# A change to a kernel

A Trainium2 kernel in raw Bass for eight cores. Each change is traced through the code before it is run; then its result is given, and at the end why.

## The inputs

From the reference program:

~~~python
D_MODEL = 1024
BATCH = 8
SEQ = 2048
DEPTH = 1
MEM_TOKENS = 256
MLSTM_WIDTH = D_MODEL
MLSTM_HEADS = 4
MLSTM_HEAD_DIM = MLSTM_WIDTH // MLSTM_HEADS
MLSTM_CONV = 4
MLSTM_QKV_BLOCK = 4
MLSTM_CHUNK = 64
MOBA_WIDTH = D_MODEL // 2
MOBA_HEADS = 4
MOBA_HEAD_DIM = MOBA_WIDTH // MOBA_HEADS
MOBA_BLOCK = 256
MOBA_TOP_K = 3
MOBA_QUERY_GROUP = 32
MEM_WIDTH = D_MODEL // 2
MEM_HEADS = 4
MEM_HEAD_DIM = MEM_WIDTH // MEM_HEADS
MIX_WIDTH = MLSTM_WIDTH + MOBA_WIDTH + MEM_WIDTH
IN_SPLITS = (MLSTM_WIDTH, MLSTM_WIDTH, MOBA_WIDTH, MOBA_WIDTH, MOBA_WIDTH, MOBA_WIDTH, MEM_WIDTH, MEM_WIDTH)
IN_WIDTH = 2 * MLSTM_WIDTH + 4 * MOBA_WIDTH + 2 * MEM_WIDTH
ROPE_THETA = 10000.0
DEEPNORM_ALPHA = (2 * DEPTH) ** 0.25
DEEPNORM_BETA = (8 * DEPTH) ** -0.25
LN_EPS = 1e-5
def setup_inputs(seed: int = 0) -> dict:
    key = jax.random.key(seed)
    ks = jax.random.split(key, 20)
    f32 = jnp.float32
    nrm = lambda k, shp: jax.random.normal(k, shp, dtype=f32)
    x = nrm(ks[0], (BATCH, SEQ, D_MODEL))
    mem = nrm(ks[1], (BATCH, MEM_TOKENS, D_MODEL))
    positions = jnp.broadcast_to(jnp.arange(SEQ, dtype=jnp.int32)[None, :], (BATCH, SEQ))
    w_in = nrm(ks[2], (D_MODEL, IN_WIDTH)) * D_MODEL ** -0.5
    mlstm_conv_w = nrm(ks[3], (MLSTM_CONV, MLSTM_WIDTH)) * MLSTM_CONV ** -0.5
    mlstm_conv_b = 0.01 * nrm(ks[4], (MLSTM_WIDTH,))
    nblk = MLSTM_WIDTH // MLSTM_QKV_BLOCK
    bshape = (nblk, MLSTM_QKV_BLOCK, MLSTM_QKV_BLOCK)
    mlstm_wq = nrm(ks[5], bshape) * MLSTM_QKV_BLOCK ** -0.5
    mlstm_wk = nrm(ks[6], bshape) * MLSTM_QKV_BLOCK ** -0.5
    mlstm_wv = nrm(ks[7], bshape) * MLSTM_QKV_BLOCK ** -0.5
    mlstm_w_gates = nrm(ks[8], (3 * MLSTM_WIDTH, 2 * MLSTM_HEADS)) * (3 * MLSTM_WIDTH) ** -0.5
    b_i = 0.1 * nrm(ks[9], (MLSTM_HEADS,))
    b_f = jnp.linspace(3.0, 6.0, MLSTM_HEADS, dtype=f32) + 0.01 * nrm(ks[10], (MLSTM_HEADS,))
    mlstm_b_gates = jnp.concatenate([b_i, b_f])
    mlstm_norm_g = 1.0 + 0.02 * nrm(ks[11], (MLSTM_WIDTH,))
    mlstm_skip = 1.0 + 0.02 * nrm(ks[12], (MLSTM_WIDTH,))
    w_mem_kv = nrm(ks[13], (D_MODEL, 2 * MEM_WIDTH)) * D_MODEL ** -0.5
    w_out = nrm(ks[14], (MIX_WIDTH, D_MODEL)) * MIX_WIDTH ** -0.5 * DEEPNORM_BETA
    ln_g = 1.0 + 0.02 * nrm(ks[15], (D_MODEL,))
    ln_b = 0.02 * nrm(ks[16], (D_MODEL,))
    return {'x': x, 'mem': mem, 'positions': positions, 'w_in': w_in,
            'mlstm_conv_w': mlstm_conv_w, 'mlstm_conv_b': mlstm_conv_b,
            'mlstm_wq': mlstm_wq, 'mlstm_wk': mlstm_wk, 'mlstm_wv': mlstm_wv,
            'mlstm_w_gates': mlstm_w_gates, 'mlstm_b_gates': mlstm_b_gates,
            'mlstm_norm_g': mlstm_norm_g, 'mlstm_skip': mlstm_skip,
            'w_mem_kv': w_mem_kv, 'w_out': w_out, 'ln_g': ln_g, 'ln_b': ln_b}
~~~

## The kernel

This version passes the check below. Parts that the changes do not touch are left out, as marked.

~~~python
import numpy as np
from contextlib import ExitStack
import concourse.bass as bass
import concourse.mybir as mybir
from concourse.bass_utils import run_bass_kernel_spmd
F32 = mybir.dt.float32
BF16 = mybir.dt.bfloat16
I32 = mybir.dt.int32
AF = mybir.ActivationFunctionType
ALU = mybir.AluOpType
AX = mybir.AxisListType
P = 128
# ... lines 13 to 27 left out
    def inc(self, *label):
        self.n += 1
        if self.first:
            assert label not in self.at, (self.name, label)
            self.at[label] = self.n * self.step
        assert self.at[label] == self.n * self.step, (self.name, label)
        return self.sem, self.step
# ... lines 35 to 53 left out
    def is_full(self, key):
        return self.full[self.of[key]], self.nth[key]
    def is_free(self, key):
        return self.free[self.of[key]], self.nth[key]
# ... lines 58 to 65 left out
    def wait_ge(self, sem, value):
        if self.seen.get(sem.name, 0) < value:
            self.eng.wait_ge(sem, value)
            self.seen[sem.name] = value
# ... lines 70 to 75 left out
    for c, it in main:
# ... lines 77 to 83 left out
def make_plan():
    MM = 0.2147
    plan = []
    wl = [("xm", 0, 0), ("xm", 1, 0), ("k", 0, 0), ("v", 0, 0)]
    for j in range(4):
        wl += [("zm", 0, j), ("zm", 1, j)]
        if j < 3:
            wl += [("xm", 0, j + 1), ("xm", 1, j + 1), ("k", 0, j + 1), ("v", 0, j + 1)]
    wl += [("km", 0, 0), ("vm", 0, 0), ("q", 0, 0), ("qc", 0, 0)]
    for T in range(4):
        wl += [("za", 0, T), ("zc", 0, T)] + ([("q", 0, T + 1), ("qc", 0, T + 1)] if T < 3 else [])
    last = {"xm": 8, "zm": 8, "vm": 2}
    def tile(kind, c, j):
        n = 2 * MM * (0.5 if kind == "km" else 1.0)
        ev = [(n, ("pj", kind, c, j, s)) for s in range(4)]
        if c % 4 == min(4, last.get(kind, 4)) - 1:
            g = wl.index((kind, c // 4, j))
            if g + 3 < len(wl):
                ev.append((0, ("ldw", g + 3)))
# ... lines 103 to 107 left out
    def xm_conv(j):
        ev = [(0, ("halo", j))] if j else []
        for c in range(9):
            if c < 8:
                ev += tile("xm", c, j)
# ... lines 113 to 124 left out
        for kind, c in (("v", 0), ("k", 1), ("v", 1)):
# ... lines 126 to 131 left out
    plan += [e for _, e in [(0, ("trv", 0, k)) for k in range(4)] + xm_conv(0) + [(0, ("tra", 0)), (0, ("G",))] + gates(0)]
    N = [(i, h) for i in range(16) for h in range(4)]
    for j in range(4):
        main = []
        for n in range(16):
# ... lines 137 to 149 left out
            if j:
                if n == 1:
                    main.append((0, ("st1", j - 1)))
                if 2 <= n < 6:
                    main.append((0, ("hn", j - 1, n - 2)))
# ... lines 155 to 157 left out
                if 3 <= n < 7:
                    main.append((0.5, ("tr", j - 1, n - 3)))
# ... lines 160 to 162 left out
        for c in range(8):
            fill += tile("zm", c, j)
            if j < 3 and c % 2 == 1:
                fill.append((0, ("trv", j + 1, c // 2)))
        fill.append((0, ("ldx", j + 2)))
        if j < 3:
            fill += xm_conv(j + 1) + [(0, ("tra", j + 1))] + gates(j + 1)
        else:
            fill += tiles("km", 0) + tiles("vm", 0) + tiles("q", 0) + tiles("qc", 0)
# ... lines 172 to 181 left out
    for idx, it in enumerate(items):
# ... lines 183 to 193 left out
    for T in range(4):
        plan += [e for _, e in tiles("za", T) + tiles("zc", T)] + [("ldx", 4 + T + 2)] * (T < 2)
# ... lines 196 to 198 left out
        if T == 0:
            main += [(0, ("st1", 3)), (0, ("st2", 3)), (0, ("hn", 3, 0))]
            extra = [[(0.5, ("tr", 3, h))] + ([(0, ("hn", 3, h + 1))] if h < 3 else []) for h in range(4)]
            extra[3] += [(0, ("spill", 3)), (0, ("ldln",)), (0, ("ldwo",)), (0, ("kmb",)), (0, ("ldcat", 0))]
# ... lines 203 to 238 left out
                        o2.append(sel[k // step])
                o = o2
            fill += o
        if T < 3:
            fill += tiles("qc", T + 1)
        plan += weave(main, fill)
    plan.append(("ldr",))
    for i in range(12, 16):
        plan += [e for _, e in osl(i)]
    plan.append(("ln2", 15))
    return plan, wl, items, heads
def build_nc(counts):
    nc = bass.Bass("TRN2", target_bir_lowering=False)
    def din(name, shape, dt=F32):
        return nc.dram_tensor(name, list(shape), dt, kind="ExternalInput").ap()
    xT_d = din("xT", [DM, NT])
    x_d = din("x", [NT, DM])
    memT_d = din("memT", [DM, 256])
    pos_d = din("pos", [1, NT], I32)
    w_in_d = din("w_in", [DM, INW])
    w_kv_d = din("w_kv", [DM, 1024])
    w_out_d = din("w_out", [2048, DM])
    convw_d = din("convw", [P, 8, 4])
    convb_d = din("convb", [P, 8])
    wq_d = din("wq_bd", [P, 8, P])
    wk_d = din("wk_bd", [P, 8, P])
    wv_d = din("wv_bd", [P, 8, P])
    wg_d = din("wg", [P, 24, 8])
    wqT_d = din("wqT_bd", [P, 8, P])
    wkT_d = din("wkT_bd", [P, 8, P])
    wvT_d = din("wvT_bd", [P, 8, P])
    bg_d = din("bg", [1, 8])
    ng_d = din("normg", [P, 8])
    sk_d = din("skip", [P, 8])
    lng_d = din("ln_g", [1, DM])
    lnb_d = din("ln_b", [1, DM])
    invf_d = din("invf", [P, 1])
# ... lines 276 to 281 stand in the diff
    xT_v = xT_d.rearrange("(kc p) t -> p kc t", p=P)
    memT_v = memT_d.rearrange("(kc p) t -> p kc t", p=P)
    PLAN, WL, ITEMS, HEADS = make_plan()
    W_COL = {"xm": 0, "zm": 1024, "q": 2048, "k": 2560, "v": 3072, "za": 3584, "qc": 4096, "zc": 4608}
    with ExitStack() as es:
        ARENA_BYTES = 206 * 1024 - 4800
        arena = es.enter_context(nc.sbuf_tensor("arena", [P, ARENA_BYTES // 2], BF16))
        ps = [es.enter_context(nc.psum_tensor("ps%d" % k, [P, 512], F32)) for k in range(8)]
        def view(off, shape, dt=BF16):
            esz = 2 if dt == BF16 else 4
            n = 1
            for s_ in shape[1:]:
                n *= s_
            nbytes = n * esz
            assert off % 4 == 0 and off + nbytes <= ARENA_BYTES, (off, nbytes)
            ap = arena[0:shape[0], off // 2: (off + nbytes) // 2]
            if dt != BF16:
                ap = ap.bitcast(dt)
            if len(shape) == 3:
                ap = ap.rearrange("p (a b) -> p a b", a=shape[1])
            elif len(shape) == 4:
                ap = ap.rearrange("p (a b c) -> p a b c", a=shape[1], b=shape[2])
            return ap
        def sb(name, shape, dt):
            return es.enter_context(nc.sbuf_tensor(name, shape, dt))
        ident = sb("ident", [P, P], BF16)
        onesb = sb("onesb", [P, P], BF16)
        ones32 = sb("ones32", [P, P], F32)
        U32 = sb("U32", [P, P], F32)
        triT = sb("triT", [P, P], BF16)
        triAB = sb("triAB", [P, 512], BF16)
        esel = sb("esel", [8, 8, P], BF16)
        one1 = sb("one1", [P, 1], F32)
        eps1 = sb("eps1", [P, 1], F32)
        bgrow = sb("bg_s", [P, 8], F32)
        invf = sb("invf_s", [P, 1], F32)
        convw = sb("convw_s", [P, 8, 4], F32)
# ... lines 319 to 326 left out
        WR = [view(32768 + 8192 * s_, [P, 8, 512]) for s_ in range(3)]
        X = [view(57344 + 8192 * s_, [P, 8, 512]) for s_ in range(2)]
# ... lines 329 to 348 left out
        SM = view(188720, [P, 2, P])
        WQB, WKB, WVB = [view(189232 + 2048 * s_, [P, 8, P]) for s_ in range(3)]
        DIAG = view(195376, [P, 8, 4, P])
        o = 203568
        GB = view(o, [P, 8, 16])
        WX = [view(o + 256 + 256 * s_, [P, 64], F32) for s_ in range(2)]
        GT = view(o + 768, [P, 64], F32)
        GI = view(o + 1024, [P, 4, 8], F32)
        LF = view(o + 1152, [P, 16], F32)
        ST6 = view(o + 1216, [P, 16, 6], F32)
        MV = [view(o + 1600 + 128 * s_, [P, 16, 2], F32) for s_ in range(2)]
        V2, RSTD, NMR = [view(o + 1856 + 64 * s_, [P, 16], F32) for s_ in range(3)]
        MEMT = view(83968, [P, 8, 256])
        KMT = view(88064, [P, 4, 256])
        VM = view(90112, [P, 2, 512])
        QA = [view(100448, [P, 4, 512]), view(92208, [P, 4, 512])]
        QC = view(104544, [P, 4, 512])
        WO = view(108640, [P, 16, 1024])
        XROW = [view(141408, [P, DM], F32), view(145504, [P, DM], F32), view(0, [P, DM], F32), view(4096, [P, DM], F32)]
        LNG, LNB = view(96304, [P, DM], F32), view(149600, [P, DM], F32)
        T2 = view(192816, [P, 2, 512], F32)
        GSB = view(157872, [P, 16, 8], F32)
        TOP8 = view(158384, [P, 16, 8], F32)
        SELB = view(158896, [P, 16, 8])
        ST4 = view(159152, [P, 2, 12], F32)
        MV4 = view(159248, [P, 2, 2], F32)
        SC4 = view(159264, [P, 2, 4], F32)
        CATHI = view(159920, [P, 2, 8 * 512])
        CATHI = [CATHI[:, s_, :].rearrange("p (c t) -> p c t", c=8) for s_ in range(2)]
        E = view(176304, [P, 4, 512])
        ESUM = view(180400, [P, 2, 512], F32)
        RDEN = view(184496, [P, 2, 512], F32)
        OSB = view(188720, [P, 2, 512], F32)
        CATA = [view(196912, [P, 8, 512])] * 3 + [view(73728, [P, 8, 512])]
        SELT = [view(83968, [8, 4, 512]), view(153776, [8, 4, 512])]
        def sig(name, step=1):
            return Sig(nc, es, counts, name, step)
# ... lines 386 to 391 stand in the diff
        d_bd, d_bdT = sig("d_bd", 16), sig("d_bdT", 16)
        d_mem, d_wo, d_ln = sig("d_mem", 16), sig("d_wo", 16), sig("d_ln", 16)
        d_cats, d_catl = sig("d_cats", 16), [sig("d_catl%d" % k, 16) for k in range(2)]
        d_xr = [sig("d_xr%d" % k, 16) for k in range(4)]
        d_y = [sig("d_y%d" % k, 16) for k in range(4)]
        consts, pads, dw = sig("consts"), sig("pads"), sig("dw")
        trig_v, trig_a = sig("trig_v"), sig("trig_a")
        rot = sig("rot")
        halo = sig("halo")
        glog, gvec, wx = sig("glog"), sig("gvec"), sig("wx")
        cbf, skipx = sig("cbf"), sig("skipx")
        st, stat_v, stat_a = sig("st"), sig("stat_v"), sig("stat_a")
        hn, tgd, outm = sig("hn"), sig("tgd"), sig("outm")
        km, top, gscore = sig("km"), sig("top"), sig("gscore")
        pv, esum = sig("pv"), sig("esum")
        rdn, gated = sig("rdn"), sig("gated")
        lnv, lna = sig("lnv"), sig("lna")
# ... lines 409 to 414 stand in the diff
        def xslot(kind, j):
            n = j if kind in ("xm", "zm", "k", "v") else 4 + j
            return n, n % 2
        def by_act(kind, c):
            return c % 4 != 3 if kind == "xm" else kind in ("qc", "v", "vm") or (kind == "km" and c % 2 == 1)
        def item_head(idx):
            kind, T, h = ITEMS[idx][0:3]
            return 8 * T + h + (0 if kind == "m" else 4)
        def by_pe(g):
            return g % 8 < 4 or g < 8
        def row_slot(i):
            return i % 2 if i < 14 else i - 12
        def tot_slot(i, h):
            return (4 * i + h) % 20
        def uses(ev):
            kind, a = ev[0], ev[1:]
            if kind == "pj":
                return [a[0:3]] if a[3] == 0 else [], [a[0:3]] if a[3] == 3 else []
            if kind == "gate":
                return [("gate", a[0])] if a[1] == 0 else [], [("gate", a[0])] if a[1] == 3 else []
            if kind == "O":
                return [ev[0:3]] if a[2] == 0 else [], [ev[0:3]] if a[2] == 3 else []
            if kind == "D":
                both = [ev + (0,), ev + (1,)]
                return both, both
            if kind == "sc":
                return [("s", a[0])], [("s", a[0])]
            if kind == "pv":
                g = item_head(a[0])
                own = [("o", g)] + ([("den", g)] if by_pe(g) else [])
                return own if a[0] == HEADS[g][0] else [], own if a[0] == HEADS[g][-1] else []
            if kind == "den":
                return ([], []) if by_pe(a[0]) else ([ev], [ev])
            if kind in ("conv", "G", "cum", "U", "S", "num", "tr", "sg", "sT"):
                return [ev], [ev]
            return [], []
        BANK, ended, going = {}, [-8 + b for b in range(8)], set()
        for n, ev in enumerate(PLAN):
            begins, ends = uses(ev)
            for u in begins:
                BANK[u] = min((b for b in range(8) if b not in going), key=lambda b: ended[b])
                going.add(BANK[u])
            for u in ends:
                going.remove(BANK[u])
                ended[BANK[u]] = n + 0.1 * ends.index(u)
        LAST_M = {T: max(k for k, it in enumerate(ITEMS) if it[0] == "m" and it[1] == T) for T in range(4)}
        LAST_I = {T: max(k for k, it in enumerate(ITEMS) if it[1] == T) for T in range(4)}
        with nc.Block() as block:
            @block.tensor
            def _(pe):
                w = Waits(pe)
                def acquire(b, key):
                    prev = bank.turn(b, key)
                    if prev is not None:
                        w.wait_ge(*bank.is_free(prev))
                def project(kind, c, j, s):
                    key = (kind, c, j)
                    b = BANK[key]
                    g, sl = wslot(kind, c, j)
# ... lines 474 to 486 stand in the diff
                        if kind == "v":
                            mm = pe.matmul(ps[b][:], X[j % 2][:, kc, sl128[c]], WR[sl][:, kc, :], start=kc == 0, stop=kc == 7)
                        elif kind == "km":
                            mm = pe.matmul(ps[b][:, 0:256], WR[sl][:, kc, cs], MEMT[:, kc, :], start=kc == 0, stop=kc == 7)
                        elif kind == "vm":
                            mm = pe.matmul(ps[b][:], MEMT[:, kc, cs], WR[sl][:, kc, :], start=kc == 0, stop=kc == 7)
                        else:
                            mm = pe.matmul(ps[b][:], WR[sl][:, kc, cs], X[xslot(kind, j)[1]][:, kc, :], start=kc == 0, stop=kc == 7)
                    if s == 3:
                        mm.then_inc(*bank.filled(key))
                def conv(c, j):
                    b = BANK["conv", c, j]
                    w.wait_ge(*dw[c])
                    w.wait_ge(*(halo[j] if j else pads["xm"]))
                    w.wait_ge(*bank.is_free(("xm", c, j)))
                    acquire(b, ("conv", c, j))
                    for tap in range(4):
                        mm = pe.matmul(ps[b][:], DIAG[:, c, tap, :], XM[j % 2][:, c, tap:tap + 512], start=tap == 0, stop=tap == 3)
                    mm.then_inc(*bank.filled(("conv", c, j)))
                def gate_weights():
                    w.wait_ge(*d_bdT["wg"])
                    b = BANK["G",]
                    acquire(b, ("G",))
                    for c in range(8):
                        pe.matmul(ps[b][:, 16 * c:16 * c + 8], WT32[0][:, c, :], WG32[:, c, :], start=True, stop=False)
                        pe.matmul(ps[b][:, 16 * c:16 * c + 8], WT32[1][:, c, :], WG32[:, 8 + c, :], start=False, stop=True)
                        mm = pe.matmul(ps[b][:, 16 * c + 8:16 * c + 16], WT32[2][:, c, :], WG32[:, 16 + c, :], start=True, stop=True)
                    mm.then_inc(*bank.filled(("G",)))
                def gate(j, ci):
                    b = BANK["gate", j]
                    if ci == 0:
                        w.wait_ge(*bank.is_free(("G",)))
                        for c in range(8):
                            w.wait_ge(*bank.is_free(("conv", c, j)))
                        acquire(b, ("gate", j))
                    for c in range(8):
# ... lines 523 to 577 left out
                def transposes(j, h):
                    w.wait_ge(*consts["last"])
                    b = BANK["tr", j, h]
                    acquire(b, ("tr", j, h))
                    pT = ps[b][:].bitcast(BF16)
                    for ci in range(4):
                        w.wait_ge(*hn[j, h, ci])
                        for ec in range(2):
                            mm = pe.transpose(pT[:, ci * 256 + ec * P:ci * 256 + (ec + 1) * P], HN[:, ci, ec * P:(ec + 1) * P], ident[:])
                    mm.then_inc(*bank.filled(("tr", j, h)))
                def scores(idx):
# ... lines 589 to 592 left out
                    if kind == "m":
                        w.wait_ge(*bank.is_free(("km", h, 0)))
                        w.wait_ge(*bank.is_free(("qc", h, T)))
# ... lines 596 to 619 left out
                def values(idx):
# ... lines 621 to 640 left out
                            mm.then_inc(*bank.filled(("den", g)))
                    if kind == "m":
                        w.wait_ge(*bank.is_free(("vm", half, 0)))
                        mm = pe.matmul(ps[bo][:], VM[:, half, h * P:(h + 1) * P], e, start=first, stop=last)
                    elif kind == "w":
                        w.wait_ge(*bank.is_free(("v", (2 * n + half) % 4, (2 * n + half) // 4)))
                        mm = pe.matmul(ps[bo][:], VA[:, 2 * n + half, h * P:(h + 1) * P], e, start=first, stop=False)
                    else:
                        w.wait_ge(*bank.is_free(("v", 3, n // 2)))
                        for hf in range(2):
                            mm = pe.matmul(ps[bo][:, 256:512], VA[:, 2 * n + hf, h * P:(h + 1) * P], e[:, hf * 256:(hf + 1) * 256], start=False, stop=hf == 1)
                    mm.then_inc(*(bank.filled(("o", g)) if last else pv.inc(idx)))
                def denominator(g):
                    if not by_pe(g):
                        b = BANK["den", g]
                        acquire(b, ("den", g))
                        w.wait_ge(*esum[HEADS[g][-1]])
                        pe.matmul(ps[b][:], ones32[:], ESUM[:, g % 2, :], start=True, stop=True).then_inc(*bank.filled(("den", g)))
                def sel_gate(T):
                    b = BANK["sg", T]
                    acquire(b, ("sg", T))
                    w.wait_ge(*km["mean"])
                    for h in range(4):
                        w.wait_ge(*rot["q", h, T])
                        for q4 in range(4):
                            mm = pe.matmul(ps[b][:, (4 * h + q4) * 8:(4 * h + q4 + 1) * 8], QA[T % 2][:, h, sl128[q4]], kmb[:, h, :], start=True, stop=True)
                    mm.then_inc(*bank.filled(("sg", T)))
                def sel_turn(T, h):
                    b = BANK["sT", T, h]
                    acquire(b, ("sT", T, h))
                    w.wait_ge(*gscore["pen", T])
                    for q4 in range(4):
                        mm = pe.transpose(ps[b][:].bitcast(BF16)[0:8, sl128[q4]], SELB[:, 4 * h + q4, :], ident[:])
                    mm.then_inc(*bank.filled(("sT", T, h)))
                def output(i, half, s):
                    T = i // 4
# ... lines 677 to 683 stand in the diff
                        src = CATA[T][:, kc, sl128[i % 4]] if kc < 8 else CATHI[T % 2][:, kc - 8, sl128[i % 4]]
                        mm = pe.matmul(ps[b][:], src, WO[:, kc, half * 512:(half + 1) * 512], start=kc == 0, stop=kc == 15)
                    if s == 3:
                        mm.then_inc(*bank.filled(("O", i, half)))
                for ev in PLAN:
                    kind, a = ev[0], ev[1:]
                    if kind == "pj":
                        project(*a)
                    elif kind == "conv":
                        conv(*a)
                    elif kind == "G":
                        gate_weights()
                    elif kind == "gate":
                        gate(*a)
                    elif kind == "cum":
                        cumulate(*a)
                    elif kind == "U":
                        unit(*a)
                    elif kind == "S":
                        m_scores(*a)
                    elif kind == "D":
                        m_delta(*a)
                    elif kind == "num":
                        m_num(*a)
                    elif kind == "tr":
                        transposes(*a)
                    elif kind == "sc":
                        scores(*a)
                    elif kind == "pv":
                        values(*a)
                    elif kind == "den":
                        denominator(*a)
                    elif kind == "sg":
                        sel_gate(*a)
                    elif kind == "sT":
                        sel_turn(*a)
# ... lines 720 to 722 left out
            def _(act):
                w = Waits(act)
                def evacuate(kind, c, j):
                    key = (kind, c, j)
                    src = ps[BANK[key]]
                    if kind in ("zm", "za", "zc"):
                        w.wait_ge(*bank.is_full(key))
                        if kind == "zm":
                            dst = CATM[j % 2][:, c, :]
                            if j >= 2:
                                w.wait_ge(*d_cats[j - 2])
                        else:
                            dst = CATHI[j % 2][:, c + (4 if kind == "zc" else 0), :]
# ... lines 736 to 742 left out
                    elif by_act(kind, c):
                        w.wait_ge(*bank.is_full(key))
                        if kind == "xm":
# ... lines 746 to 750 left out
                        elif kind == "qc":
                            dst, src_ = QC[:, c, :], src[:]
                            if j == 0:
                                w.wait_ge(*bank.is_free(("tr", 2, 3)))
                            else:
                                w.wait_ge(*bank.is_full(("s", LAST_M[j - 1])))
                        elif kind == "km":
# ... lines 758 to 761 left out
                def conv(c, j):
                    w.wait_ge(*bank.is_full(("conv", c, j)))
                    w.wait_ge(*d_small["skip"])
                    if j >= 2:
                        w.wait_ge(*bank.is_free(("tr", j - 2, 3)))
# ... lines 767 to 816 left out
                def stat_root(j):
# ... lines 818 to 820 left out
                    if j:
                        w.wait_ge(*hn[j - 1, 3, 3])
                    act.activation(out=RSTD, in_=V2, func=AF.Exp, scale=-0.5).then_inc(*stat_a.inc("rstd", j))
                def normalise(j, h):
                    w.wait_ge(*stat_v["nmr", j])
                    prev = (j, h - 1) if h else (j - 1, 3)
                    if prev[0] >= 0:
                        w.wait_ge(*bank.is_full(("tr",) + prev))
                    for ci in range(4):
                        n = 4 * ci + h
                        act.activation(out=HN[:, ci, :], in_=TOT[:, tot_slot(4 * j + ci, h), 0:256], func=AF.Identity, scale=RSTD[:, n:n + 1], bias=NMR[:, n:n + 1]).then_inc(*hn.inc(j, h, ci))
# ... lines 832 to 856 left out
                def sel_turn(T, h):
                    w.wait_ge(*bank.is_full(("sT", T, h)))
                    if T == 2:
                        w.wait_ge(*bank.is_full(("vm", 1, 0)))
# ... lines 861 to 868 left out
                for ev in PLAN:
                    kind, a = ev[0], ev[1:]
                    if kind == "pj" and a[3] == 3:
# ... lines 872 to 874 left out
                    elif kind == "tra":
# ... lines 876 to 888 left out
                    elif kind == "hn":
# ... lines 890 to 901 left out
            def _(dve):
# ... lines 903 to 930 left out
                def evacuate(kind, c, j):
# ... lines 932 to 945 left out
                    elif kind in ("xm", "km") and not by_act(kind, c):
                        w.wait_ge(*bank.is_full(key))
                        if kind == "xm":
# ... lines 949 to 953 left out
                def carry(j):
                    for c in range(8):
                        w.wait_ge(*bank.is_free(("xm", c, j - 1)))
                    if j >= 2:
                        w.wait_ge(*bank.is_full(("conv", 7, j - 2)))
                    dve.tensor_copy(XM[j % 2][:, :, 0:3], XM[(j - 1) % 2][:, :, 512:515]).then_inc(*halo.inc(j))
# ... lines 960 to 1036 left out
                def stat_mean(j):
                    w.wait_ge(*stat_a["rstd", j])
                    if j:
                        w.wait_ge(*hn[j - 1, 3, 3])
                    dve.scalar_tensor_tensor(NMR, MV[j % 2][:, :, 0], -1.0, RSTD, ALU.mult, ALU.mult).then_inc(*stat_v.inc("nmr", j))
                def transposes(j, h):
                    pT = ps[BANK["tr", j, h]][:].bitcast(BF16).rearrange("p (ci ec t) -> p ci ec t", ci=4, ec=2)
                    w.wait_ge(*bank.is_full(("tr", j, h)))
                    w.wait_ge(*skipx[j, h, 1])
                    for ec in range(2):
# ... lines 1047 to 1052 left out
                        stt.then_inc(*(tgd.inc(j, h) if ec == 0 else bank.freed(("tr", j, h))))
                def block_sums(j):
                    for h in range(4):
                        w.wait_ge(*rot["k", h, j])
                        dve.tensor_reduce(km32[:, h, 2 * j:2 * j + 2], KA[:, h, 512 * j:512 * j + 512].rearrange("p (n k) -> p n k", n=2), AX.X, ALU.add).then_inc(*km.inc("sum", h, j))
                def block_means():
                    w.wait_ge(*km["sum", 3, 3])
                    dve.tensor_scalar(kmb[:], km32[:], 1.0 / 256.0, None, ALU.mult).then_inc(*km.inc("mean"))
# ... lines 1061 to 1079 left out
                def denominator(g):
# ... lines 1081 to 1084 left out
                    w.wait_ge(*bank.is_free(("zc", hh, T) if hh < 4 else ("za", hh - 4, T)))
# ... lines 1086 to 1133 left out
                for ev in PLAN:
# ... lines 1135 to 1137 left out
                    elif kind == "pj" and a[3] == 3:
                        evacuate(*a[0:3])
                    elif kind == "halo":
# ... lines 1141 to 1154 left out
                        m_stats(*a)
                    elif kind == "st1":
                        stat_square(*a)
                    elif kind == "st2":
                        stat_mean(*a)
                    elif kind == "tr":
                        transposes(*a)
                    elif kind == "kmr":
                        block_sums(*a)
                    elif kind == "kmb":
                        block_means()
                    elif kind == "pv":
                        values(*a)
                    elif kind == "den":
                        denominator(*a)
                    elif kind == "sg":
                        sel_gate(*a)
                    elif kind == "smax":
                        sel_max(*a)
                    elif kind == "spen":
                        sel_penalty(*a)
                    elif kind == "O" and a[2] == 3:
                        output(*a[0:2])
                    elif kind == "ln1":
                        row_stats(*a)
                    elif kind == "ln2":
                        row_scale(*a)
            @block.gpsimd
            def _(pool):
                w = Waits(pool)
                def load(s, label, dst, src):
                    pool.dma_start(out=dst, in_=src).then_inc(*s.inc(*label))
                def band(t, pattern, base, op=ALU.is_ge):
                    pool.affine_select(out=t, in_=t, pattern=pattern, compare_op=op, fill=0.0, base=base, channel_multiplier=-1).then_inc(*consts.inc(consts.n))
                def load_weights(g):
                    kind, part, j = WL[g]
# ... lines 1191 to 1196 stand in the diff
                        src = w_in_v[:, :, W_COL[kind] + 512 * part:W_COL[kind] + 512 * part + 512]
# ... lines 1198 to 1205 stand in the diff
                    load(d_pos, (j,), POS, pos_d[:, 512 * j:512 * j + 512].partition_broadcast(P))
                def rotate(kind, c, j):
                    key = (kind, c, j)
                    w.wait_ge(*bank.is_free(key))
                    if kind == "k":
                        dst = KA[:, c, 512 * j:512 * j + 512]
                    else:
                        dst = QA[j % 2][:, c, :]
                        if j == 0:
                            w.wait_ge(*bank.is_free(("tr", 2, 3)))
                        elif j == 1:
                            w.wait_ge(*bank.is_full(("U", 15, 5)))
                        else:
                            w.wait_ge(*bank.is_full(("s", LAST_I[j - 2])))
                    pool.tensor_tensor(dst, RT1, RT2, ALU.add).then_inc(*rot.inc(*key))
                def m_copy(i, h):
                    w.wait_ge(*bank.is_free(("D", i, h, 0)))
                    w.wait_ge(*bank.is_free(("D", i, h, 1)))
                    w.wait_ge(*bank.is_full(("num", i, h)))
                    pool.tensor_copy(CBF[:, h, :, 0:257], C32[:, h, :, 0:257]).then_inc(*cbf.inc(i, h))
                def gated_out(j, h):
                    for ec in range(2):
                        c = 2 * h + ec
                        w.wait_ge(*(tgd[j, h] if ec == 0 else bank.is_free(("tr", j, h))))
                        w.wait_ge(*bank.is_free(("zm", c, j)))
                        pool.tensor_tensor(CATM[j % 2][:, c, :], TG[:, ec, :], CATM[j % 2][:, c, :], ALU.mult).then_inc(*outm.inc(j, h, ec))
                load(d_x[0], ("lo",), X[0][:, 0:4, :], xT_v[:, 0:4, 0:512])
                load(d_w0[0], ("w",), WR[0][:, :, 0:P], w_in_v[:, :, 0:P])
                load(d_x[0], (0,), X[0][:, 4:8, :], xT_v[:, 4:8, 0:512])
                for c in range(1, 4):
                    load(d_w0[c], ("w",), WR[0][:, :, c * P:(c + 1) * P], w_in_v[:, :, c * P:(c + 1) * P])
                pool.memset(ident[:], 1.0).then_inc(*consts.inc("one", "ident"))
                w.wait_ge(*consts["one", "ident"])
                pool.affine_select(out=ident[:], in_=ident[:], pattern=[[1, P]], compare_op=ALU.is_equal, fill=0.0, base=0, channel_multiplier=-1).then_inc(*consts.inc("ident"))
                pool.memset(XM[0][:, :, 0:3], 0.0).then_inc(*pads.inc("xm"))
                load_weights(1)
                load_pos(0)
                load(d_bd, ("q",), WQB[:], wq_d)
                load(d_bd, ("k",), WKB[:], wk_d)
                load(d_bd, ("v",), WVB[:], wv_d)
                load_weights(2)
                load_x(1)
                for t in (onesb, ones32, one1, U32, triT, triAB, esel):
                    pool.memset(t[:], 1.0).then_inc(*consts.inc("one", t.name))
                pool.memset(eps1[:], LN_EPS).then_inc(*consts.inc("eps"))
                w.wait_ge(*consts["eps"])
                band(U32[:], [[1, P]], 0)
                band(triT[:], [[1, P]], 0)
                band(triAB[:, 0:256], [[1, 256]], 0)
                band(triAB[:, 256:512], [[1, 256]], -128)
                band(esel[:], [[1, 8], [0, P]], 0, ALU.is_equal)
                pool.memset(negm[:], 0.0).then_inc(*consts.inc("neg"))
                w.wait_ge(*consts["neg"])
                pool.tensor_scalar(triAB[:], triAB[:], -1.0, 30000.0, ALU.add, ALU.mult).then_inc(*consts.inc("tri"))
                for j in range(4, 8):
                    pool.memset(negm[:].rearrange("p h (j r c) -> p h j r c", j=4, r=2)[:, :, j - 4, :, j:8], -1e30).then_inc(*(consts.inc("last") if j == 7 else consts.inc("neg", j)))
                pool.memset(C32, 0.0).then_inc(*pads.inc("C"))
                for s_ in range(2):
# ... lines 1264 to 1273 stand in the diff
                        rotate(*a[0:3])
                    elif kind == "cb":
                        m_copy(*a)
                    elif kind == "tr":
                        gated_out(*a)
                    elif kind == "ldm":
# ... lines 1280 to 1296 stand in the diff
                def load_trig(T):
                    w.wait_ge(*d_trs[3])
                    w.wait_ge(*bank.is_free(("q", 3, T - 1) if T else ("k", 3, 3)))
                    sp.dma_start(out=TRIG, in_=trig_d[T]).then_inc(*d_trl.inc(T))
                def spill_out(j):
                    w.wait_ge(*outm[j, 3, 1])
                    sp.dma_start(out=catm_d[j], in_=CATM[j % 2]).then_inc(*d_cats.inc(j))
                def load_out(T):
                    w.wait_ge(*d_cats[T])
                    if T == 0:
                        w.wait_ge(*hn[3, 3, 3])
                    elif T < 3:
                        w.wait_ge(*bank.is_full(("O", 4 * T - 1, 1)))
                    else:
                        w.wait_ge(*rot["q", 3, 3])
                    sp.dma_start(out=CATA[T], in_=catm_d[T]).then_inc(*d_catl[T // 3].inc(T))
                def store_row(i):
                    s_ = row_slot(i)
                    w.wait_ge(*lnv["y", i])
                    sp.dma_start(out=y_d[sl128[i], :], in_=XROW[s_]).then_inc(*d_y[s_].inc(i))
                    if i + 2 < 14:
                        w.wait_ge(*d_y[s_][i])
                        load_row(i + 2)
                small = [(invf, invf_d), (convw, convw_d), (convb, convb_d), (normg, ng_d), (bgrow, bg_d.partition_broadcast(P)), (skipv, sk_d)]
                for n, (dst, src) in enumerate(small):
                    sp.dma_start(out=dst[:], in_=src).then_inc(*(d_small.inc("skip") if n == 5 else d_small.inc(n)))
                w.wait_ge(*d_w[1][1])
                for n, (dst, src) in enumerate([(WT32[0], wqT_d), (WT32[1], wkT_d), (WT32[2], wvT_d), (WG32, wg_d)]):
# ... lines 1325 to 1331 stand in the diff
                    elif kind == "spill":
                        spill_out(*a)
                    elif kind == "ldcat":
                        load_out(*a)
                    elif kind == "ldln":
                        w.wait_ge(*hn[3, 3, 3])
                        w.wait_ge(*bank.is_full(("U", 15, 5)))
                        sp.dma_start(out=LNG, in_=lng_d.partition_broadcast(P)).then_inc(*d_ln.inc("g"))
                        sp.dma_start(out=LNB, in_=lnb_d.partition_broadcast(P)).then_inc(*d_ln.inc("b"))
                        load_row(0)
                        load_row(1)
                    elif kind == "ldr":
                        w.wait_ge(*bank.is_full(("s", LAST_I[3])))
                        load_row(14)
                        load_row(15)
                    elif kind == "ln2":
                        store_row(*a)
                for i in range(12, 16):
                    w.wait_ge(*d_y[row_slot(i)][i])
    return nc
def build():
    counts = {}
    build_nc(counts)
    return build_nc(counts)
def _prep_shared(inp):
    f = np.float32
    sh = {}
    sh["w_in"] = np.ascontiguousarray(inp["w_in"], dtype=f)
    sh["w_kv"] = np.ascontiguousarray(inp["w_mem_kv"], dtype=f)
    sh["w_out"] = np.ascontiguousarray(inp["w_out"], dtype=f)
    sh["convw"] = np.ascontiguousarray(np.asarray(inp["mlstm_conv_w"], dtype=f).T.reshape(8, P, 4).transpose(1, 0, 2))
    sh["convb"] = np.ascontiguousarray(np.asarray(inp["mlstm_conv_b"], dtype=f).reshape(8, P).T)
    def bd(w):
        w = np.asarray(w, dtype=f)
        full = np.zeros((8, P, P), dtype=f)
        for g in range(256):
            c, r = divmod(g * 4, P)
# ... lines 1369 to 1413 left out
~~~

## The check

Each version is built for the chip and then run in the instruction-level simulator with its race detector on. The run must end, and the outputs must be finite and agree with the reference within bounds. A version can fail by a data race, a semaphore race, a deadlock, NaN or inf, wrong values, a read of memory that it has not written, or a refusal by the build. The simulator fills memory that was never written with NaN and refuses most reads of bytes that still belong to an earlier tile.

## Change 1, to the kernel above

~~~diff
--- before.py
+++ after.py
@@ -276,6 +276,9 @@
     y_d = nc.dram_tensor("y", [NT, DM], F32, kind="ExternalOutput").ap()
     catm_d = nc.dram_tensor("catm_s", [4, P, 8, 512], BF16, kind="Internal").ap()
     trig_d = nc.dram_tensor("trig_s", [4, P, 1024], F32, kind="Internal").ap()
+    wb_d = nc.dram_tensor("wb_s", [10, P, 8, 512], BF16, kind="Internal").ap()
+    xb_d = nc.dram_tensor("xb_s", [4, P, 8, 512], BF16, kind="Internal").ap()
+    wob_d = nc.dram_tensor("wob_s", [P, 16, 1024], BF16, kind="Internal").ap()
     w_in_v = w_in_d.rearrange("(kc p) n -> p kc n", p=P)
     w_kv_v = w_kv_d.rearrange("(kc p) n -> p kc n", p=P)
     w_out_v = w_out_d.rearrange("(kc p) n -> p kc n", p=P)
@@ -386,6 +389,9 @@
         bank = Psum(nc, es, counts)
         d_small = sig("d_small", 16)
         d_w = [sig("d_w%d" % k, 16) for k in range(3)]
+        d_wb = [sig("d_wb%d" % k, 16) for k in range(3)]
+        d_ws, d_xs, d_wos = sig("d_ws", 16), sig("d_xs", 16), sig("d_wos", 16)
+        d_xb = [sig("d_xb%d" % k, 16) for k in range(2)]
         d_w0 = [sig("d_w0%d" % c, 16) for c in range(4)]
         d_x = [sig("d_x%d" % k, 16) for k in range(2)]
         d_pos, d_trs, d_trl = sig("d_pos", 16), sig("d_trs", 16), sig("d_trl", 16)
@@ -409,6 +415,9 @@
         sl128 = [slice(i * P, (i + 1) * P) for i in range(16)]
         TWO_PI = 2.0 * np.pi
         LN_S = float(np.log(SC256))
+        KEPT = [("xm", 0), ("xm", 1), ("zm", 0), ("zm", 1), ("k", 0), ("v", 0), ("q", 0), ("qc", 0), ("za", 0), ("zc", 0)]
+        def first_use(g):
+            return not any(WL[k][0:2] == WL[g][0:2] for k in range(g))
         def wslot(kind, c, j):
             g = WL.index((kind, c // 4, j))
             return g, g % 3
@@ -474,13 +483,15 @@
                     if s == 0:
                         if g == 0:
                             w.wait_ge(*d_w0[c]["w"])
+                        elif first_use(g):
+                            w.wait_ge(*d_w[sl][g])
                         else:
-                            w.wait_ge(*d_w[sl][g])
+                            w.wait_ge(*d_wb[sl][g])
                         if kind in ("km", "vm"):
                             w.wait_ge(*d_mem["mem"])
                         else:
                             n, xs = xslot(kind, j)
-                            w.wait_ge(*d_x[xs][n])
+                            w.wait_ge(*(d_x if n < 4 else d_xb)[xs][n])
                         acquire(b, key)
                     cs = slice(c % 4 * P, (c % 4 + 1) * P)
                     for kc in (2 * s, 2 * s + 1):
@@ -677,7 +688,7 @@
                     b = BANK["O", i, half]
                     if s == 0:
                         acquire(b, ("O", i, half))
-                        w.wait_ge(*d_wo[3])
+                        w.wait_ge(*d_wo["w"])
                         w.wait_ge(*d_catl[T // 3][T])
                         w.wait_ge(*gated["a", 8 * T + 7])
                     for kc in range(4 * s, 4 * s + 4):
@@ -1191,6 +1202,8 @@
                     if g >= 3:
                         k0, p0, j0 = WL[g - 3]
                         w.wait_ge(*bank.is_full((k0, 1 if k0 == "vm" else 4 * p0 + 3, j0)))
+                        if first_use(g - 3) and k0 not in ("km", "vm"):
+                            w.wait_ge(*d_ws[k0, p0])
                     if kind in ("km", "vm"):
                         src = w_kv_v[:, :, 0:512] if kind == "km" else w_kv_v[:, :, 512:1024]
                     else:
@@ -1198,8 +1211,9 @@
                     load(d_w[g % 3], (g,), WR[g % 3][:], src)
                 def load_x(n):
                     if n >= 2:
-                        w.wait_ge(*bank.is_full(("zm", 7, n - 2) if n < 6 else ("zc", 3, n - 6)))
-                    load(d_x[n % 2], (n,), X[n % 2][:], xT_v[:, :, 512 * (n % 4):512 * (n % 4) + 512])
+                        w.wait_ge(*bank.is_full(("zm", 7, n - 2)))
+                        w.wait_ge(*d_xs[n - 2])
+                    load(d_x[n % 2], (n,), X[n % 2][:], xT_v[:, :, 512 * n:512 * n + 512])
                 def load_pos(j):
                     if j:
                         w.wait_ge(*trig_v["c", j - 1])
@@ -1264,10 +1278,14 @@
                     pool.memset(VU[s_][:, :, 256:258], 1.0).then_inc(*(pads.inc("ones") if s_ else pads.inc("ones0")))
                 for ev in PLAN:
                     kind, a = ev[0], ev[1:]
-                    if kind == "ldw":
+                    if kind == "ldw" and first_use(a[0]):
                         load_weights(*a)
-                    elif kind == "ldx":
+                    elif kind == "ldx" and a[0] < 4:
                         load_x(*a)
+                    elif kind == "halo":
+                        load(d_wos, (a[0],), wob_d[:, 4 * a[0]:4 * a[0] + 4, :], w_out_v[:, 4 * a[0]:4 * a[0] + 4, :])
+                        if a[0] == 1:
+                            load(d_wos, (0,), wob_d[:, 0:4, :], w_out_v[:, 0:4, :])
                     elif kind == "tra" and a[0] < 3:
                         load_pos(a[0] + 1)
                     elif kind == "pj" and a[3] == 3 and a[0] in ("q", "k"):
@@ -1280,17 +1298,31 @@
                         w.wait_ge(*bank.is_full(("U", 11, 5)))
                         w.wait_ge(*halo[3])
                         load(d_mem, ("mem",), MEMT[:], memT_v)
-                    elif kind == "ldwo":
-                        w.wait_ge(*d_cats[3])
-                        w.wait_ge(*hn[3, 3, 3])
-                        w.wait_ge(*bank.is_free(("tr", 3, 3)))
-                        for q4 in range(4):
-                            load(d_wo, (q4,), WO[:, 4 * q4:4 * q4 + 4, :], w_out_v[:, 4 * q4:4 * q4 + 4, :])
             @block.sync
             def _(sp):
                 w = Waits(sp)
                 def load_row(i):
                     sp.dma_start(out=XROW[row_slot(i)], in_=x_d[sl128[i], :]).then_inc(*d_xr[row_slot(i)].inc(i))
+                def keep_weights(g):
+                    w.wait_ge(*(d_w0[3]["w"] if g == 0 else d_w[g % 3][g]))
+                    if g == 0:
+                        for c in range(3):
+                            w.wait_ge(*d_w0[c]["w"])
+                    sp.dma_start(out=wb_d[KEPT.index(WL[g][0:2])], in_=WR[g % 3][:]).then_inc(*d_ws.inc(*WL[g][0:2]))
+                def load_weights(g):
+                    k0, p0, j0 = WL[g - 3]
+                    w.wait_ge(*bank.is_full((k0, 1 if k0 == "vm" else 4 * p0 + 3, j0)))
+                    w.wait_ge(*d_ws[WL[g][0:2]])
+                    if first_use(g - 3) and k0 not in ("km", "vm"):
+                        w.wait_ge(*d_ws[k0, p0])
+                    sp.dma_start(out=WR[g % 3][:], in_=wb_d[KEPT.index(WL[g][0:2])]).then_inc(*d_wb[g % 3].inc(g))
+                def keep_x(n):
+                    w.wait_ge(*d_x[n % 2][n])
+                    sp.dma_start(out=xb_d[n], in_=X[n % 2][:]).then_inc(*d_xs.inc(n))
+                def load_x(n):
+                    w.wait_ge(*bank.is_full(("zm", 7, n - 2) if n < 6 else ("zc", 3, n - 6)))
+                    w.wait_ge(*d_xs[3])
+                    sp.dma_start(out=X[n % 2][:], in_=xb_d[n - 4]).then_inc(*d_xb[n % 2].inc(n))
                 def spill_trig(j):
                     w.wait_ge(*trig_a["c", j])
                     sp.dma_start(out=trig_d[j], in_=TRIG).then_inc(*d_trs.inc(j))
@@ -1325,7 +1357,23 @@
                     sp.dma_start(out=dst[:], in_=src).then_inc(*(d_bdT.inc("wg") if n == 3 else d_bdT.inc(n)))
                 for ev in PLAN:
                     kind, a = ev[0], ev[1:]
-                    if kind == "tra":
+                    if kind == "pj" and a[1] % 4 == 0 and a[3] == 3:
+                        g = wslot(*a[0:3])[0]
+                        if first_use(g) and a[0] not in ("km", "vm"):
+                            keep_weights(g)
+                        if a[0] == "xm" and a[1] == 0:
+                            keep_x(a[2])
+                    elif kind == "ldw" and not first_use(a[0]):
+                        load_weights(*a)
+                    elif kind == "ldx" and a[0] >= 4:
+                        load_x(*a)
+                    elif kind == "ldwo":
+                        w.wait_ge(*d_cats[3])
+                        w.wait_ge(*hn[3, 3, 3])
+                        w.wait_ge(*bank.is_free(("tr", 3, 3)))
+                        w.wait_ge(*d_wos[3])
+                        sp.dma_start(out=WO, in_=wob_d).then_inc(*d_wo.inc("w"))
+                    elif kind == "tra":
                         spill_trig(*a)
                     elif kind == "trl":
                         load_trig(*a)
~~~

### Trace

1. The diff, hunk by hunk.
 - Three Internal DRAM tensors appear: `wb_d` [10,P,8,512], `xb_d` [4,P,8,512] and `wob_d` [P,16,1024], all BF16.
 - New semaphores: `d_wb` (three, per WR slot), `d_ws`, `d_xs` and `d_wos` (one each), and `d_xb` (two, per X slot).
 - `first_use` selects which weight loads stay on Pool; `KEPT` gives the slice of `wb_d` for each spilled weight block.
 - PE waits on `d_wb` for repeated weights, on `d_xb` for n >= 4, and on `d_wo["w"]`.
 - Pool's `load_weights` and `load_x` gain waits on `d_ws` and `d_xs`.
 - Pool's loop filters `ldw` and `ldx`, and fills `wob_d` at `halo`. Its `ldwo` block goes.
 - SP gains `keep_weights`, `load_weights`, `keep_x`, `load_x` and `ldwo`.

2. WL by number. g0..3 are xm0, xm1, k and v of j=0. g4,5 are zm of j=0; g6..9 are xm0, xm1, k, v of j=1; g10,11 are zm of j=1; g12..15 and g16,17 repeat this for the next block; g18..21 are xm0, xm1, k, v of j=3; g22,23 are zm of j=3. g24..29 are km, vm, q, qc, za, zc, and g30..41 are repeats. First uses are 0..5 and 24..29. `KEPT` holds ten keys, one for each first use except km and vm. Every repeated key is in it, so `KEPT.index` does not fail.

3. Operands and space. The spills go SBUF to DRAM with equal dtype BF16, so SP performs no cast. The casting loads F32 to BF16 remain on Pool, including DRAM to DRAM into `wob_d`. The Trainium skill's DMA page ties casts to GpSimd, and that holds here. SBUF does not grow. `WO` [P,16,1024] matches `wob_d`.

4. `wob_d`: are all four quarters written before SP reads it? `halo` events exist for j=1,2,3. The trip j=1 loads quarters 1 and 0; j=2 and j=3 load quarters 2 and 3. The increments reach 16, 32, 48 and 64. SP waits `d_wos[3]`, which is 64, the full total. Mixed partial completions cannot meet 64 early. This closes.

5. The old `ldwo` waits (`d_cats[3]`, `hn[3, 3, 3]`, `bank.is_free(("tr", 3, 3))`) all move to SP with it. PE waits for the single DMA through `d_wo["w"]`. This closes.

6. `d_wb[g % 3]`: can two loads on one slot be in flight together? SP's g=9 waits `bank.is_full` of g=6's last tile, and PE waited for `d_wb[0][6]` before that tile. Each slot's next load is therefore ordered after the earlier completion. The same argument holds for the filtered `d_w` semaphores: g=4 follows the last tile of g=1, and g=25 follows that of g=22. This closes.

7. `d_ws`: first trips on SP. Before its loop SP executes `w.wait_ge(*d_w[1][1])`. At `("pj","xm",0,0,3)` it runs `keep_weights(0)`: it waits for all four `d_w0`, then issues the DMA with `d_ws` +16, label value 16. It then runs `keep_x(0)`, which waits for `d_x[0][0]`. At `("pj","xm",4,0,3)` it runs `keep_weights(1)`: `d_w[1][1]` is already seen, and the DMA is issued on the same `d_ws`, label value 32. Between them SP has no printed wait on `d_ws`, and no PE wait is involved in either function.

8. Does anybody wait for the intermediate value? On Pool, `("ldw", 3)` calls `load_weights(3)`, with k0="xm", p0=0. `first_use(0)` is true, so `w.wait_ge(*d_ws[k0, p0])` is a wait for 16. It guards the overwrite of WR[0], which the first spill reads.

9. Can that wait be met by the other increment? The Trainium skill's DMA page says a DMA's 16 engines finish independently, so two DMAs in flight on one semaphore can fill each other's count: some completions of the second plus some of the first reach 16. It also says that completion is not FIFO per issuing engine. Is the second DMA held back until the first has landed? Its only gates are `d_w0`, `d_x[0][0]` and `d_w[1][1]`, all load completions, none of them `d_ws`. Pool's wait for 16 does not gate SP either. The two increments are therefore unordered with that wait, and WR[0] can be overwritten while spill 0 still reads it. The question stays open as a fault.

10. Comparison with semaphores whose printed waits show the need. `d_catl` is split in two so that T=3, which does not follow T=2's consumers, has its own semaphore. `d_y`, `d_x` and `d_w` are split per slot. `d_bdT` is waited at its final `"wg"` in the printed lines. `d_ws` instead uses intermediate totals with several spills in flight: `d_ws["xm",1]` at 32 for g=4 repeats the pattern with the k or v spill.

11. `d_xs`: the same form. `keep_x(0)` and `keep_x(1)` share it, and Pool's `load_x(2)` waits `d_xs[0]`=16. `keep_x(1)` waits only `d_x[1][1]`, from an early unconditional load. Before it SP passes `load_weights(6)`, which waits on `d_ws`, not `d_xs`.

12. SP's `load_x(4)`: is `d_xs[3]` reachable? In the fill of j=2 the order is the zm tiles, then `fill.append((0, ("ldx", j + 2)))` which is `ldx 4`, and then `xm_conv(j + 1)` with the tiles of xm j=3. `keep_x(3)` runs at `("pj","xm",0,3,3)`, after `ldx 4` in SP's own program unless the weave, whose body is left out, reorders the fill. SP would wait for 64 with only `keep_x(0..2)` issued, 48 in all. SP would be waiting for a DMA it issues later itself, which is a hang.

13. `load_x(2)` and `load_x(3)` on Pool need `keep_x(0)` and `keep_x(1)`, which SP issues in the prologue and the fill of j=0. Those do arrive. The hang thus belongs to the middle of the run, at block j=2.

14. `xb_d` and `wb_d` reads: `load_weights(6)` waits `d_ws["xm",0]` and also `d_ws["v",0]`. The data path is intended to be covered, but it inherits the counter weakness of step 9. No operand illegality or unwritten name was found beyond this.

15. Ranking. Two faults stand. The shared `d_ws` is met first, at Pool's `ldw 3` in the opening microseconds: its wait for 16 can be met by increments of `keep_weights(0)` and `keep_weights(1)` together, since nothing orders them. The hang on `d_xs[3]` needs the run to reach block 2. With the race detector on, the expected first failure is the semaphore race; the hang is the alternative if that detector treats the two spills as ordered.

Verdict before the run: it fails with a semaphore race (chance of passing: 3 in 100).

### Result

The version failed with a semaphore race.

~~~text
SemaphoreRace: Pool (I-9166) waits for semaphore $123 d_ws >= 16, which can be met by SP (I-9592) (incremented it to 16) and also by SP (I-9595) (incremented it to 32): on hardware the wait may pass after either.
~~~

## Trying a fix

Steps 8 and 9 found it: Pool's wait for `d_ws` >= 16 is meant for the spill of WR[0], and SP's increments to 16 and 32 come from `keep_weights(0)` and `keep_weights(1)`. Step 12 covers the wait in `d_xs` that SP cannot pass.

~~~diff
--- before.py
+++ after.py
@@ -391,5 +391,5 @@
         d_w = [sig("d_w%d" % k, 16) for k in range(3)]
         d_wb = [sig("d_wb%d" % k, 16) for k in range(3)]
-        d_ws, d_xs, d_wos = sig("d_ws", 16), sig("d_xs", 16), sig("d_wos", 16)
+        d_xs, d_wos = [sig("d_xs%d" % k, 16) for k in range(4)], sig("d_wos", 16)
         d_xb = [sig("d_xb%d" % k, 16) for k in range(2)]
         d_w0 = [sig("d_w0%d" % c, 16) for c in range(4)]
@@ -417,4 +417,5 @@
         LN_S = float(np.log(SC256))
         KEPT = [("xm", 0), ("xm", 1), ("zm", 0), ("zm", 1), ("k", 0), ("v", 0), ("q", 0), ("qc", 0), ("za", 0), ("zc", 0)]
+        d_ws = {k: sig("d_ws_%s%d" % k, 16) for k in KEPT}
         def first_use(g):
             return not any(WL[k][0:2] == WL[g][0:2] for k in range(g))
@@ -1204,5 +1205,5 @@
                         w.wait_ge(*bank.is_full((k0, 1 if k0 == "vm" else 4 * p0 + 3, j0)))
                         if first_use(g - 3) and k0 not in ("km", "vm"):
-                            w.wait_ge(*d_ws[k0, p0])
+                            w.wait_ge(*d_ws[k0, p0]["w"])
                     if kind in ("km", "vm"):
                         src = w_kv_v[:, :, 0:512] if kind == "km" else w_kv_v[:, :, 512:1024]
@@ -1213,5 +1214,5 @@
                     if n >= 2:
                         w.wait_ge(*bank.is_full(("zm", 7, n - 2)))
-                        w.wait_ge(*d_xs[n - 2])
+                        w.wait_ge(*d_xs[n - 2]["x"])
                     load(d_x[n % 2], (n,), X[n % 2][:], xT_v[:, :, 512 * n:512 * n + 512])
                 def load_pos(j):
@@ -1309,18 +1310,20 @@
                         for c in range(3):
                             w.wait_ge(*d_w0[c]["w"])
-                    sp.dma_start(out=wb_d[KEPT.index(WL[g][0:2])], in_=WR[g % 3][:]).then_inc(*d_ws.inc(*WL[g][0:2]))
+                    sp.dma_start(out=wb_d[KEPT.index(WL[g][0:2])], in_=WR[g % 3][:]).then_inc(*d_ws[WL[g][0:2]].inc("w"))
                 def load_weights(g):
                     k0, p0, j0 = WL[g - 3]
                     w.wait_ge(*bank.is_full((k0, 1 if k0 == "vm" else 4 * p0 + 3, j0)))
-                    w.wait_ge(*d_ws[WL[g][0:2]])
+                    w.wait_ge(*d_ws[WL[g][0:2]]["w"])
                     if first_use(g - 3) and k0 not in ("km", "vm"):
-                        w.wait_ge(*d_ws[k0, p0])
+                        w.wait_ge(*d_ws[k0, p0]["w"])
                     sp.dma_start(out=WR[g % 3][:], in_=wb_d[KEPT.index(WL[g][0:2])]).then_inc(*d_wb[g % 3].inc(g))
                 def keep_x(n):
                     w.wait_ge(*d_x[n % 2][n])
-                    sp.dma_start(out=xb_d[n], in_=X[n % 2][:]).then_inc(*d_xs.inc(n))
+                    sp.dma_start(out=xb_d[n], in_=X[n % 2][:]).then_inc(*d_xs[n].inc("x"))
                 def load_x(n):
                     w.wait_ge(*bank.is_full(("zm", 7, n - 2) if n < 6 else ("zc", 3, n - 6)))
-                    w.wait_ge(*d_xs[3])
+                    w.wait_ge(*d_xs[n - 4]["x"])
+                    if n < 6:
+                        w.wait_ge(*d_xs[n - 2]["x"])
                     sp.dma_start(out=X[n % 2][:], in_=xb_d[n - 4]).then_inc(*d_xb[n % 2].inc(n))
                 def spill_trig(j):
~~~

Every weight spill and every x spill gets its own semaphore, so a wait for 16 counts one DMA only. `load_x(4)` now needs spills 0 and 2, both issued before `ldx 4`; `load_x(5)` needs 1 and 3. The patch adds twelve semaphores, and d_ws had number 123, so 256 likely suffices. The remaining risk is a fault elsewhere in the change, such as SP's in-order waits around left-out plan lines, which the first message hid. Chance of passing: 80 in 100.

The patched version passed the check.

The run confirms that the patched version passes; it was not run on a chip. The patch cures the fault: each spill has its own semaphore, and Pool's and SP's waits keep their places. It gives up none of the change's reuse of converted data, only twelve more semaphores. The `d_ws` and `d_xs` hunks were not run apart, so the hang of step 12 was never seen. That both spills come before `ldx 4` rests partly on the left-out weave.

## Why change 1 failed

The rule comes from the Trainium skill's DMA page: one semaphore per in-flight slot, not one per stream, because only the full count of a DMA says that its data has landed.

Before the change nothing spilled `WR`. Pool was the only writer of its slots and PE the only reader, so `bank.is_full` alone guarded each overwrite.

A chip would be at risk too: Pool could overwrite `WR[0]` while spill 0 still reads it, leaving wrong bytes in `wb_d[0]`, which `load_weights(6)` later reads. Not run on a chip.

The trace in hindsight. The forecast was right. Steps 7 to 9 decided it and hold.

The first result settles step 9's question. It does not settle steps 11 and 12, of which the message says nothing. The patched version removes the wait of step 12: `d_xs` has one semaphore per spill, and for n=4 SP waits for spills 0 and 2 instead of the total over all four. Step 12 rested on the left-out weave body, as it said, and no run showed its hang. Step 15's "opening microseconds" is a guess about time.

To carry over. When several DMA spills share one semaphore and a reader waits for an intermediate total, check whether each later spill is issued only after that wait has passed, or only after the DMAs that the total counts have completed. If neither holds, give each spill that can be in flight its own semaphore, or order the later spill.
